# A change to a kernel

A Trainium2 kernel in raw Bass for eight cores. Each change is traced through the code before it is run; then its result is given, and at the end why.

## The inputs

From the reference program:

~~~python
D_MODEL = 2048
BATCH = 4
SEQ = 4096
DEPTH = 1
D_MIX = D_MODEL
D_GLA = D_MIX // 2
D_SWA = D_MIX - D_GLA
GLA_HEADS = 4
GLA_DK = D_GLA // 2 // GLA_HEADS
GLA_DV = D_GLA // GLA_HEADS
GLA_KW = GLA_HEADS * GLA_DK
GATE_RANK = 16
GATE_TAU = 16.0
GLA_CHUNK = 64
SWA_HEAD_DIM = 64
SWA_Q_HEADS = D_SWA // SWA_HEAD_DIM
SWA_KV_HEADS = 2
SWA_GROUP = SWA_Q_HEADS // SWA_KV_HEADS
SWA_KVW = SWA_KV_HEADS * SWA_HEAD_DIM
WINDOW = 128
D_FF = 4 * D_MODEL
SPLITS = (GLA_KW, GLA_KW, D_GLA, D_GLA, GATE_RANK, D_SWA, SWA_KVW, SWA_KVW)
D_IN = sum(SPLITS)
ALPHA = (2 * DEPTH) ** 0.25
BETA = (8 * DEPTH) ** -0.25
LN_EPS = 1e-5
RMS_EPS = 1e-5
kernel_name = "hybrid_gla_swa_sink_deepnorm"
def setup_inputs(seed: int = 0) -> dict:
    key = jax.random.key(seed)
    ks = jax.random.split(key, 12)
    f32 = jnp.float32
    x = jax.random.normal(ks[0], (BATCH, SEQ, D_MODEL), f32)
    col_scale = np.concatenate([np.full((s,), BETA if i in (2, 6, 7) else 1.0, np.float32)
                                for i, s in enumerate(SPLITS)])
    w_in = jax.random.normal(ks[1], (DEPTH, D_MODEL, D_IN), f32) * (D_MODEL ** -0.5) * jnp.asarray(col_scale)
    w_gk2 = jax.random.normal(ks[2], (DEPTH, GATE_RANK, GLA_KW), f32) * (GATE_RANK ** -0.5)
    b_gk = 0.1 * jax.random.normal(ks[3], (DEPTH, GLA_KW), f32)
    gla_norm_w = 1.0 + 0.02 * jax.random.normal(ks[4], (DEPTH, GLA_DV), f32)
    swa_sinks = 0.5 * jax.random.normal(ks[5], (DEPTH, SWA_Q_HEADS), f32)
    w_out = jax.random.normal(ks[6], (DEPTH, D_MIX, D_MODEL), f32) * (D_MIX ** -0.5) * BETA
    ln1_g = 1.0 + 0.02 * jax.random.normal(ks[7], (DEPTH, D_MODEL), f32)
    ln1_b = 0.02 * jax.random.normal(ks[8], (DEPTH, D_MODEL), f32)
    w_up = jax.random.normal(ks[9], (DEPTH, D_MODEL, D_FF), f32) * (D_MODEL ** -0.5)
    w_down = jax.random.normal(ks[10], (DEPTH, D_FF, D_MODEL), f32) * (D_FF ** -0.5) * BETA
    k2 = jax.random.split(ks[11], 2)
    ln2_g = 1.0 + 0.02 * jax.random.normal(k2[0], (DEPTH, D_MODEL), f32)
    ln2_b = 0.02 * jax.random.normal(k2[1], (DEPTH, D_MODEL), f32)
    return {"x": x, "w_in": w_in, "w_gk2": w_gk2, "b_gk": b_gk, "gla_norm_w": gla_norm_w,
            "swa_sinks": swa_sinks, "w_out": w_out, "ln1_g": ln1_g, "ln1_b": ln1_b,
            "w_up": w_up, "w_down": w_down, "ln2_g": ln2_g, "ln2_b": ln2_b}
~~~

## The kernel

This version passes the check below. Parts that the changes do not touch are left out, as marked.

~~~python
import contextlib
import numpy as np
import concourse.bass as bass
import concourse.mybir as mybir
from concourse.bass_utils import run_bass_kernel_spmd
F32 = mybir.dt.float32
BF16 = mybir.dt.bfloat16
AF = mybir.ActivationFunctionType
ALU = mybir.AluOpType
D = 2048
NTOK = 2048
NT = 1024
# ... lines 13 to 15 left out
RMS_EPS = 1e-5
# ... lines 17 to 27 left out
class Prog:
# ... lines 29 to 69 left out
    def add(self, eng, fn, reads=(), writes=(), stream=None):
# ... lines 71 to 105 left out
        for key, (val, d) in best.items():
# ... lines 107 to 109 left out
            waits.append(d)
# ... lines 111 to 121 left out
    def emit(self, block, sems_eng, sems_stream):
# ... lines 123 to 128 left out
        def run(h, e):
            for op in self.ops[e]:
                for d in op.waits:
                    sem = sems_stream[d.stream] if d.stream is not None else sems_eng[d.eng]
# ... lines 133 to 152 left out
def drive(main, *lights):
    debt = [0.0 for _ in lights]
    while advance(main):
        for i, (g, rate) in enumerate(lights):
            debt[i] += rate
            while debt[i] >= 1.0:
                debt[i] -= 1.0
                if not advance(g):
                    debt[i] = -1e9
def build_program():
# ... lines 163 to 166 left out
    xT_own = din("xT_own", [16, 128, 2048])
    xT_prev = din("xT_prev", [16, 128, 2048])
    w_kv = din("w_kv", [128, 4608])
    w_qs = din("w_qs", [4, 128, 4096])
    w_gla = din("w_gla", [12, 128, 4096])
# ... lines 172 to 184 left out
    with es:
# ... lines 186 to 188 left out
        XR = [sb(f"xreg{i}", [128, 16384], BF16) for i in range(2)]
        RA = sb("racc", [128, 32768], BF16)
        EX = sb("rext", [128, 8192], BF16)
        EY = sb("rexu", [128, 4096], BF16)
        ident_b = sb("ident_b", [128, 128], BF16)
        ones_b = sb("ones_b", [128, 64], BF16)
        masks_b = sb("masks_b", [128, 4, 128], BF16)
        pat_f = sb("pat_f", [128, 512], F32)
        wgk2_b = sb("wgk2_b", [128, 512], BF16)
        negb = sb("negb", [128, 4], F32)
        normw_bc = sb("normw_bc", [128, 256], F32)
        sinkexp = sb("sinkexp", [128, 8], F32)
        ksT = sb("ksT", [128, 2, 1152], BF16)
        vs = sb("vs", [128, 9, 128], BF16)
        tmpr_t = sb("tmpr", [128, 2, 512], F32)
        S_f = sb("S_f", [128, 4, 256], F32)
        S_b = sb("S_b", [128, 4, 256], BF16)
        negcC = sb("negcC", [128, 4, 8], F32)
        eC = sb("eC", [128, 4, 8], F32)
# ... lines 208 to 212 left out
        def f32v(reg, off, n):
            return reg[:, off:off + 2 * n].bitcast(F32)
        c_f = f32v(RA, 0, 4096).rearrange("p (h t) -> p h t", h=4)
        tmpf = [f32v(RA, 8192 + i * 1024, 512) for i in range(4)]
        qsT = [RA[:, 12288 + i * 4096: 12288 + (i + 1) * 4096].rearrange("p (c t) -> p c t", c=4) for i in range(2)]
        ktT = [RA[:, 20480 + i * 1024: 20480 + (i + 1) * 1024] for i in range(2)]
        qtT = [RA[:, 22528 + i * 1024: 22528 + (i + 1) * 1024] for i in range(2)]
        kd_tok = [RA[:, 24576 + i * 1024: 24576 + (i + 1) * 1024].rearrange("p (t d) -> p t d", d=128) for i in range(2)]
        v_tok = [r.rearrange("p (t e) -> p t e", e=256) for r in (RA[:, 26624:28672], EY[:, 2048:4096])]
        gw = f32v(RA, 28672, 2048).rearrange("p (t e) -> p t e", e=256)
        PT = [EX[:, i * 512:(i + 1) * 512] for i in range(8)]
        swtmp = [f32v(EX, 4096 + i * 1024, 512) for i in range(2)]
        kdT = [EX[:, 6144 + i * 512: 6144 + (i + 1) * 512] for i in range(2)]
        At4 = [EX[:, 7168 + i * 512: 7168 + (i + 1) * 512] for i in range(2)]
        gla_h = [EY[:, 1024 + i * 256:1280 + i * 256] for i in range(4)]
        gkloT = EY[:, 0:1024]
        vsT_h = [tmpr_t[:, i, 0:256].bitcast(BF16) for i in range(2)]
# ... lines 230 to 235 stand in the diff
        acc = [f32v(RA, t * 4096, 2048) for t in range(8)]
        def record(P, wplan):
            T = P.t
            wlog = []
            bank_ctr = [0]
            def next_bank():
                i = bank_ctr[0] % 8
                bank_ctr[0] += 1
                return ps[i]
            small_ctr = [0]
            def next_small(n=1):
                if n > 1 and small_ctr[0] % n:
                    small_ctr[0] += n - small_ctr[0] % n
                i = small_ctr[0] % 64
                small_ctr[0] += n
                return small[:, i:i + n]
            def mm(out, lhsT, rhs, start, stop):
                P.add("pe", lambda h: h.matmul(out, lhsT=lhsT, rhs=rhs, start=start, stop=stop), [lhsT, rhs], [out])
            def tr(out, in_):
                P.add("pe", lambda h: h.transpose(out, in_, ident_b[:]), [in_, ident_b[:]], [out])
            def act(out, in_, func, bias=None, scale=None, accum_out=None):
                kw = {}
                rd = [in_]
                wr = [out]
                if bias is not None:
                    kw["bias"] = bias
                    if not isinstance(bias, float):
                        rd.append(bias)
                if scale is not None:
                    kw["scale"] = scale
                    if not isinstance(scale, float):
                        rd.append(scale)
                if accum_out is not None:
                    kw["accum_out"] = accum_out
                    wr.append(accum_out)
                P.add("act", lambda h: h.activation(out, in_, func, **kw), rd, wr)
            def tt(out, in0, in1, op):
                P.add("dve", lambda h: h.tensor_tensor(out, in0, in1, op), [in0, in1], [out])
            def ts(out, in0, s1, s2, op0, op1):
                rd = [in0] + [s for s in (s1, s2) if s is not None and not isinstance(s, float)]
                P.add("dve", lambda h: h.tensor_scalar(out, in0, s1, s2, op0, op1), rd, [out])
            def stt(out, in0, scalar, in1, op0, op1):
                rd = [in0, in1] + ([] if isinstance(scalar, float) else [scalar])
                P.add("dve", lambda h: h.scalar_tensor_tensor(out, in0, scalar, in1, op0, op1), rd, [out])
            def cp(eng, out, in_):
                if eng == "act":
                    P.add("act", lambda h: h.copy(out, in_), [in_], [out])
                else:
                    P.add(eng, lambda h: h.tensor_copy(out, in_), [in_], [out])
            def memset(out, v):
                P.add("dve", lambda h: h.memset(out, v), [], [out])
            def dma(q, stream, out, in_, reads, writes):
                P.add(q, lambda h: h.dma_start(out=out, in_=in_), reads, writes, stream=stream)
# ... lines 289 to 291 left out
            def alloc_w(j):
                while len(walloc) <= j:
                    _, nk, ncols = wplan[len(walloc)]
# ... lines 295 to 298 left out
                    walloc.append((lo, lo + n))
# ... lines 300 to 308 left out
                    src_ap, nk, ncols = wplan[j]
                    out = w_view(lo, nk, ncols)
                    dma("pool", f"w{j % 6}", out, src_ap.rearrange("p (k n) -> p k n", n=ncols), [], [out])
                    wissued[0] += 1
            def load_w(src_ap, nk, ncols):
                i = len(wlog)
                wlog.append((src_ap, nk, ncols))
                if wplan is None:
                    return i, w_view(0, nk, ncols)
                issue_w()
                assert wissued[0] > i
                return i, w_view(alloc_w(i)[0], nk, ncols)
            def release_w(i):
                if wplan is not None:
# ... lines 323 to 330 stand in the diff
                        xq.append((f"x{half * 4 + kg}", out, piece))
            def issue_x(n):
# ... lines 333 to 353 stand in the diff
                first_own = p == 2
                tok0 = pi * NT
                xT = XV[p % 2]
                mixT = XV[(p + 1) % 2]
                def proj_fm(wv, c0, m, half, bk):
                    for kc in range(16):
                        mm(bk[0:m, :], wv[:, kc, c0:c0 + m], xT[:, kc, half * 512:(half + 1) * 512], kc == 0, kc == 15)
                def proj_tm(wv, c0, n, t, out_ap):
                    for kc in range(16):
                        mm(out_ap, xT[:, kc, t * 128:(t + 1) * 128], wv[:, kc, c0:c0 + n], kc == 0, kc == 15)
                def ks_copies(bk, c0, n):
# ... lines 365 to 426 stand in the diff
                        bkb = next_bank()[:, :].bitcast(BF16)
# ... lines 428 to 445 stand in the diff
                            act(tf[:, j * 128:(j + 1) * 128], c_f[:, h, cj * 128:(cj + 1) * 128], AF.Exp,
                                bias=negcC[:, h, cj:cj + 1], scale=1.0 / 16.0)
                        tt(kdT[half], bk[:, :], tf, ALU.mult)
                    def v_step(tq):
                        bk = next_bank()
                        for j in range(2):
                            proj_tm(wv, 0, 256, tq * 2 + j, bk[:, j * 256:(j + 1) * 256])
                        cp("dve" if tq % 2 else "act", v_tok[hb][:, tq * 2:tq * 2 + 2, :], bk[:, :].rearrange("p (t e) -> p t e", t=2))
                    k_step(0)
                    yield
# ... lines 456 to 485 stand in the diff
                        for j in range(2):
                            proj_tm(wg, 0, 256, tq * 2 + j, bk[:, j * 256:(j + 1) * 256])
                        tf = tmpf[2 + tq % 2]
                        act(tf, bk[:, :], AF.Exp, scale=-1.0)
                        act(tf, tf, AF.Ln, bias=1.0)
                        act(tf, tf, AF.Exp, scale=-1.0)
                        tt(tf, tf, bk[:, :], ALU.mult)
                        tt(gw[:, tq * 2:tq * 2 + 2, :], tf.rearrange("p (t e) -> p t e", t=2),
                           normw_bc[:].unsqueeze(1).to_broadcast([128, 2, 256]), ALU.mult)
                        if tq == 3:
                            release_w(gi)
                        yield
                def gla_chunks(h):
# ... lines 499 to 546 stand in the diff
                        for c in range(4):
                            bk = next_bank()
                            proj_fm(wq2[c // 2][1], (c % 2) * 128, 128, half, bk)
                            cp("dve" if c % 2 else "act", qsT[g][:, c, half * 512:(half + 1) * 512], bk[:, :])
                            if half == 1 and c % 2:
                                release_w(wq2[c // 2][0])
                            yield
                def swa_blocks(g):
                    def st1(b):
                        for pq in range(2):
                            for kb in range(2):
                                bk = next_bank()
                                kcol = (b + kb) * 128
                                mm(bk[:, :], ksT[pq * 64:(pq + 1) * 64, g, kcol:kcol + 128],
                                   qsT[g][pq * 64:(pq + 1) * 64, :, b * 128:(b + 1) * 128], True, True)
                                mi = 1 if kb == 1 else (3 if (first_own and b == 0) else 2)
                                pt = PT[(b % 2) * 4 + pq * 2 + kb]
                                act(pt, bk[:, :], AF.Exp, scale=0.125)
                                ptv = pt.rearrange("p (c t) -> p c t", c=4)
                                tt(ptv, ptv, masks_b[:, mi, :].unsqueeze(1).to_broadcast([128, 4, 128]), ALU.mult)
                    def st2(b):
                        bn_ = next_bank()
                        bd_ = next_bank()
                        for pq in range(2):
                            for kb in range(2):
                                mm(bn_[pq * 64:(pq + 1) * 64, :], vs[:, b + kb, g * 64:(g + 1) * 64],
                                   PT[(b % 2) * 4 + pq * 2 + kb], kb == 0, kb == 1)
                        for pq in range(2):
                            for kb in range(2):
                                mm(bd_[pq * 64:(pq + 1) * 64, :], ones_b[:, :], PT[(b % 2) * 4 + pq * 2 + kb], kb == 0, kb == 1)
                        sw = swtmp[b % 2]
                        tt(sw.rearrange("p (c t) -> p c t", c=4), bd_[:, :].rearrange("p (c t) -> p c t", c=4),
                           sinkexp[:, g * 4:(g + 1) * 4].unsqueeze(2).to_broadcast([128, 4, 128]), ALU.add)
                        act(sw, sw, AF.Ln)
                        act(sw, sw, AF.Exp, scale=-1.0)
                        tt(mixT[:, 8 + 4 * g: 12 + 4 * g, b * 128:(b + 1) * 128],
                           bn_[:, :].rearrange("p (c t) -> p c t", c=4), sw.rearrange("p (c t) -> p c t", c=4), ALU.mult)
                    st1(0)
                    yield
                    for b in range(8):
                        if b + 1 < 8:
                            st1(b + 1)
                            yield
                        st2(b)
                        yield
                def carry():
                    for g in range(2):
# ... lines 594 to 615 stand in the diff
                old = chain(*late)
                late.clear()
                drive(misc(), (old, 1.0))
                drive(old)
                def load_res(t):
                    dma("sp", f"z{t}", acc[t], x_own[tok0 + t * 128: tok0 + (t + 1) * 128, :], [], [acc[t]])
                drive(swa_proj(0))
                b0, b1 = swa_blocks(0), swa_blocks(1)
                g0, g1, g2, g3 = [gla_chunks(h) for h in range(4)]
                drive(gla_proj(0), (b0, 0.75))
                drive(gla_proj(1), (b0, 0.4), (g0, 1.0))
                drive(g0)
                drive(gla_proj(2), (b0, 0.3), (g1, 1.0))
                drive(g1)
                drive(b0)
                drive(gla_proj(3), (g2, 1.0))
                drive(g2)
# ... lines 633 to 643 left out
                drive(qs1)
                drive(g3)
                wo = {}
                wov = {}
                for q in range(4):
                    for kh in range(2):
                        if q < 2:
                            wo[q, kh], wov[q, kh] = load_w(w_out[q * 2 + kh], 8, 512)
                        else:
                            lo = (q - 2) * 8192 + kh * 4096
                            out = XR[p % 2][:, lo:lo + 4096].rearrange("p (k n) -> p k n", n=512)
                            dma("pool", f"wo{q * 2 + kh}", out, w_out[q * 2 + kh].rearrange("p (k n) -> p k n", n=512), [], [out])
                            wov[q, kh] = out
                def op_unit(q, t):
                    bk = next_bank()
                    for kc in range(16):
                        mm(bk[:, :], mixT[:, kc, t * 128:(t + 1) * 128], wov[q, kc // 8][:, kc % 8, :], kc == 0, kc == 15)
                    zq = acc[t][:, q * 512:(q + 1) * 512]
                    stt(zq, zq, ALPHA, bk[:, :], ALU.mult, ALU.add)
                    P.add("dve", lambda hh, o=bnst[:, t, q, :], i=zq: hh.bn_stats(o, i), [zq], [bnst[:, t, q, :]])
                def stats(t):
                    mv = next_small(2)
                    st = bnst[:, t].rearrange("p a b -> p (a b)")
                    P.add("dve", lambda hh, o=mv, i=st: hh.bn_aggr(o, i), [st], [mv])
                    ln_ = next_small()
                    act(ln_, mv[:, 1:2], AF.Ln, bias=LN_EPS)
                    rs = next_small()
                    act(rs, ln_, AF.Exp, scale=-0.5)
                    return mv[:, 0:1], rs
                def centre(t, mu):
                    stt(acc[t], acc[t], mu, gbc, ALU.subtract, ALU.mult)
                def rescale(t, rs):
                    stt(acc[t], acc[t], rs, bbc, ALU.mult, ALU.add)
# ... lines 677 to 679 left out
                def to_x1T(t):
                    xb = x1b[t % 2]
                    for g8 in range(2):
                        bkb = next_bank()[:, :].bitcast(BF16)
                        for j in range(8):
                            dc = g8 * 8 + j
                            tr(bkb[:, j * 128:(j + 1) * 128], xb[:, dc * 128:(dc + 1) * 128])
                        cp("act", mixT[:, g8 * 8:(g8 + 1) * 8, t * 128:(t + 1) * 128],
                           bkb.rearrange("p (k t) -> p k t", k=8))
                def ln1(t):
                    mu, rs = stats(t)
                    centre(t, mu)
                    rescale(t, rs)
                    act(x1b[t % 2], acc[t], AF.Copy)
                    yield
                    yield
                    to_x1T(t)
                    yield
                def ln2(t):
                    mu, rs = stats(t)
# ... lines 700 to 713 left out
                for q in range(4):
                    for t in range(4):
# ... lines 716 to 726 left out
                        if q == 3:
                            lns.append(ln1(t))
                for q in range(2):
# ... lines 730 to 732 left out
                    release_w(wo[q, 0])
                    release_w(wo[q, 1])
                for t in range(4, 8):
# ... lines 736 to 738 left out
                    lns.append(ln1(t))
                hdn = XV[p % 2]
                def up_unit(wv, fcl, fc, half):
                    bk = next_bank()
                    for kc in range(16):
                        mm(bk[:, :], wv[:, kc, fcl * 128:(fcl + 1) * 128], mixT[:, kc, half * 512:(half + 1) * 512], kc == 0, kc == 15)
                    tf = tmpr[half]
                    act(tf, bk[:, :], AF.Relu)
                    tt(hdn[:, fc, half * 512:(half + 1) * 512], tf, tf, ALU.mult)
                def up_w(s, u):
                    return load_w(w_up[s * 8 + u], 16, 256)
                for s in range(4):
                    u0 = 0
                    if s == 0:
                        u0 = 3
                        first = [up_w(0, u) for u in range(u0)]
                        for half in range(2):
                            for u in range(u0):
# ... lines 757 to 761 left out
                                if half == 1:
                                    release_w(first[u][0])
                    for u in range(u0, 8):
                        wi, wv = up_w(s, u)
# ... lines 766 to 768 left out
                        release_w(wi)
                    if s == 0:
                        load_affine(1)
                    if s == 3 and pi == 0:
                        queue_xT(xT_own, 1, (p + 1) % 2)
                    def down_unit(q, t, wd):
                        bk = next_bank()
                        for fc in range(16):
                            mm(bk[:, :], hdn[:, fc, t * 128:(t + 1) * 128], wd[fc // 8][1][:, fc % 8, :], fc == 0, fc == 15)
                        zq = acc[t][:, q * 512:(q + 1) * 512]
                        if s == 0:
                            stt(zq, zq, ALPHA, bk[:, :], ALU.mult, ALU.add)
                        else:
                            tt(zq, zq, bk[:, :], ALU.add)
                        if s == 3:
                            P.add("dve", lambda hh, o=bnst[:, t, q, :], i=zq: hh.bn_stats(o, i), [zq], [bnst[:, t, q, :]])
                    def down_w(q):
                        return [load_w(w_down[s * 8 + q * 2 + fh], 8, 512) for fh in range(2)]
                    rows = s == 3 and pi == 1
                    for q in range(2 if rows else 4):
                        wd = down_w(q)
                        issue_x(2)
                        for t in range(8):
                            down_unit(q, t, wd)
                            if s == 3 and q == 3:
                                g = ln2(t)
                                advance(g)
                                lns.append(g)
                                if t % 3:
                                    late_step()
                        release_w(wd[0][0])
                        release_w(wd[1][0])
                    if rows:
                        wds = [down_w(q) for q in (2, 3)]
                        for t in range(8):
                            for i in range(2):
                                down_unit(2 + i, t, wds[i])
                            drive(ln2(t))
                        for wd in wds:
# ... lines 808 to 814 stand in the diff
        plan = record(Prog(), None)
        P = Prog()
        record(P, plan)
        for s in P.streams:
            sems_stream[s] = es.enter_context(nc.semaphore(f"sem_{s}"))
        block = es.enter_context(nc.Block())
        P.emit(block, sems_eng, sems_stream)
    return nc
def host_layout(x, w_in, w_gk2, b_gk, gla_norm_w, swa_sinks, w_out, ln1_g, ln1_b, w_up, w_down, ln2_g, ln2_b):
    f = np.float32
    w = np.asarray(w_in[0], f)
    qg, kg, vg, gg = w[:, 0:512], w[:, 512:1024], w[:, 1024:2048], w[:, 2048:3072]
    gk = w[:, 3072:3088]
    qs, ks, vsw = w[:, 3088:4112], w[:, 4112:4240], w[:, 4240:4368]
# ... lines 829 to 831 left out
    w_kv = tiles(np.concatenate([ks, vsw], axis=1), 16, 256)[0]
# ... lines 833 to 840 left out
    w_gla = np.concatenate(gla, axis=0)
# ... lines 842 to 856 left out
    common = {
        "w_kv": np.concatenate([w_kv, w_gk1.reshape(128, 512)], axis=1),
        "w_qs": tiles(qs, 16, 256),
        "w_gla": w_gla,
# ... lines 861 to 873 left out
    def pieces(rows):
        return np.ascontiguousarray(rows.reshape(4, 512, 4, 4, 128).transpose(0, 2, 4, 3, 1).reshape(16, 128, 2048))
    for c in range(8):
        b, half = c // 2, c % 2
# ... lines 878 to 880 left out
        m["xT_own"] = pieces(own)
        m["xT_prev"] = pieces(xs[b, 0:NTOK]) if half == 1 else np.zeros((16, 128, 2048), f)
        prev0 = prev if half == 1 else np.zeros((128, 128), f)
        m["masks"] = np.ascontiguousarray(np.concatenate([causal, cur, prev, prev0], axis=1))
        in_maps.append(m)
# ... lines 886 to 894 left out
        b, half = c // 2, c % 2
        out[b, half * NTOK:(half + 1) * NTOK] = res.results[c]["y"]
    return out
~~~

## The check

Each version is built for the chip and then run in the instruction-level simulator with its race detector on. The run must end, and the outputs must be finite and agree with the reference within bounds. A version can fail by a data race, a semaphore race, a deadlock, NaN or inf, wrong values, a read of memory that it has not written, or a refusal by the build. The simulator fills memory that was never written with NaN and refuses most reads of bytes that still belong to an earlier tile. The race detector takes semaphore waits and drains, with what follows from them, as order. Queue order serves between TensorE's matmuls and transposes, except in the row-tile case below; on another engine it does not order a compute instruction's write after an earlier compute instruction's read, whatever the distance. It also counts as data races, when nothing orders them, two engines on one PSUM bank and 32-partition quadrant, reads included; two matmuls from different row tiles of one tiling mode into one bank and quadrant; and two Pool instructions in which different Q7 cores both read or both write the same 16 partitions, the cores being counted from each operand's start partition. A wait on an engine's compute instruction covers its earlier compute instructions. Most reads of SBUF or PSUM bytes last written under another tensor's name are refused, padding included.

## Change 1, to the kernel above

~~~diff
--- before.py
+++ after.py
@@ -230,6 +230,11 @@
         junk = tmpr_t[:, 0, 0:128].bitcast(BF16)
         tmpr = [tmpr_t[:, i, :] for i in range(2)]
         x1b = [EY[:, i * 2048:(i + 1) * 2048] for i in range(2)]
+        x_tok = RA[:, 12288:28672].rearrange("p (t e) -> p t e", e=2048)
+        kd_all = RA[:, 28672:32768].rearrange("p (t e) -> p t e", e=512)
+        kd_tmp = [EY[:, 1024 + i * 512:1536 + i * 512] for i in range(4)]
+        m_late = f32v(XR[1], 0, 8192).rearrange("p (k e) -> p k e", e=512)
+        m_all = EX[:, :].rearrange("p (k e) -> p k e", e=512)
         gbc = f32v(EX, 0, 2048)
         bbc = f32v(EX, 4096, 2048)
         XV = [XR[i][:, :].rearrange("p (k t) -> p k t", k=16) for i in range(2)]
@@ -323,8 +328,8 @@
                     wrel.add(i)
                     issue_w()
             xq = []
-            def queue_xT(src, pi, reg):
-                for half in range(2):
+            def queue_xT(src, pi, reg, halves=(0, 1)):
+                for half in halves:
                     for kg in range(4):
                         out = XV[reg][:, kg * 4:(kg + 1) * 4, half * 512:(half + 1) * 512]
                         piece = src[pi * 8 + half * 4 + kg].rearrange("p (k t) -> p k t", k=4)
@@ -333,21 +338,18 @@
                 for _ in range(min(n, len(xq))):
                     s, out, in_ = xq.pop(0)
                     dma("pool", s, out, in_, [], [out])
-            queue_xT(xT_prev, 0, 0)
-            issue_x(4)
+            queue_xT(xT_prev, 1, 1, (1, 0))
             dma("pool", "c0", wgk2_b[:], w_gk2, [], [wgk2_b[:]])
             dma("pool", "c1", ident_b[:], ident_in, [], [ident_b[:]])
             dma("sp", "c2", negb[:], b_gk, [], [negb[:]])
             dma("sp", "c3", pat_f[:], scanpat, [], [pat_f[:]])
             dma("sp", "c4", normw_bc[:], normw.partition_broadcast(128), [], [normw_bc[:]])
             dma("sp", "c5", sinkexp[:], sinks, [], [sinkexp[:]])
-            memset(S_f[:], 0.0)
-            memset(S_b[:], 0.0)
             memset(ones_b[:], 1.0)
-            memset(ksT[:], 0.0)
-            memset(vs[:], 0.0)
             ts(negb[:], negb[:], -1.0, None, ALU.mult, ALU.bypass)
             late = []
+            prev_w = []
+            prev_k = []
             def do_pass(p):
                 full = p >= 2
                 pi = p % 2
@@ -365,62 +367,93 @@
                     for g in range(2):
                         for d in range(2):
                             cp("dve" if g == d else "act", ksT[d * 64:(d + 1) * 64, g, c0:c0 + n], bk[g * 64:(g + 1) * 64, 0:n])
+                def gk_unit(wg1, half):
+                    hs = slice(half * 512, (half + 1) * 512)
+                    bk = next_bank()
+                    for j in range(4):
+                        for i in range(4):
+                            mm(bk[32 * i:32 * (i + 1), :], wg1[:, 4 * i + j, :], xT[:, 4 * i + j, hs], j == 0, j == 3)
+                    cp("act", gkloT[:, hs], bk[:, :])
+                def decay_unit(half):
+                    hs = slice(half * 512, (half + 1) * 512)
+                    for h in range(4):
+                        bk = next_bank()
+                        mm(bk[:, :], wgk2_b[:, h * 128:(h + 1) * 128], gkloT[:, hs], True, True)
+                        tf = tmpf[(h * 2 + half) % 4]
+                        act(tf, bk[:, :], AF.Exp, bias=negb[:, h:h + 1], scale=-1.0)
+                        act(tf, tf, AF.Ln, bias=1.0)
+                        P.add("dve", lambda hh, o=c_f[:, h, hs], d0=pat_f[:, :], d1=tf:
+                              hh.tensor_tensor_scan(o, d0, d1, 0.0, ALU.mult, ALU.add), [pat_f[:, :], tf],
+                              [c_f[:, h, hs]])
                 def misc():
-                    need = full or pi == 1
-                    if need:
-                        w1i, wall = load_w(w_kv, 1, 4608)
-                        w1 = wall[:, 0, 0:4096].rearrange("p (k n) -> p k n", n=256)
-                        wg1 = wall[:, 0, 4096:4608].rearrange("p (k n) -> p k n", n=32)
-                    else:
-                        w1i, wg1 = load_w(w_kv[:, 4096:4608], 16, 32)
+                    w1i, wall = load_w(w_kv, 1, 4608)
+                    w1 = wall[:, 0, 0:4096].rearrange("p (k n) -> p k n", n=256)
+                    wg1 = wall[:, 0, 4096:4608].rearrange("p (k n) -> p k n", n=32)
                     issue_x(8)
                     for half in range(2):
-                        hs = slice(half * 512, (half + 1) * 512)
+                        gk_unit(wg1, half)
+                        bv = next_bank()
+                        proj_fm(w1, 128, 128, half, bv)
+                        cp("dve", vsT_h[half], bv[:, :])
+                        yield
+                        decay_unit(half)
+                        yield
                         bk = next_bank()
+                        proj_fm(w1, 0, 128, half, bk)
+                        ks_copies(bk, 128 + half * 512, 512)
+                        yield
+                        bkb = next_bank()[:, :].bitcast(BF16)
                         for j in range(4):
-                            for i in range(4):
-                                mm(bk[32 * i:32 * (i + 1), :], wg1[:, 4 * i + j, :], xT[:, 4 * i + j, hs], j == 0, j == 3)
-                        cp("act", gkloT[:, hs], bk[:, :])
-                        if not full:
-                            yield
-                        if full:
-                            bv = next_bank()
-                            proj_fm(w1, 128, 128, half, bv)
-                            cp("dve", vsT_h[half], bv[:, :])
-                            yield
-                        elif pi == 1 and half == 1:
-                            bk = next_bank()
-                            for kc in range(16):
-                                mm(bk[:, 0:128], w1[:, kc, 0:128], xT[:, kc, 896:1024], kc == 0, kc == 15)
-                            ks_copies(bk, 1024, 128)
-                            bk = next_bank()
-                            proj_tm(w1, 128, 128, 7, bk[:, 0:128])
-                            cp("act", vs[:, 8, :], bk[:, 0:128])
-                            yield
-                        for h in range(4):
-                            bk = next_bank()
-                            mm(bk[:, :], wgk2_b[:, h * 128:(h + 1) * 128], gkloT[:, hs], True, True)
-                            tf = tmpf[(h * 2 + half) % 4]
-                            act(tf, bk[:, :], AF.Exp, bias=negb[:, h:h + 1], scale=-1.0)
-                            act(tf, tf, AF.Ln, bias=1.0)
-                            P.add("dve", lambda hh, o=c_f[:, h, hs], d0=pat_f[:, :], d1=tf:
-                                  hh.tensor_tensor_scan(o, d0, d1, 0.0, ALU.mult, ALU.add), [pat_f[:, :], tf],
-                                  [c_f[:, h, hs]])
-                        if full:
-                            yield
-                            bk = next_bank()
-                            proj_fm(w1, 0, 128, half, bk)
-                            ks_copies(bk, 128 + half * 512, 512)
-                            yield
-                            bkb = next_bank()[:, :].bitcast(BF16)
-                            for j in range(4):
-                                tr(bkb[:, j * 128:(j + 1) * 128], vsT_h[half][:, j * 128:(j + 1) * 128])
-                            cp("act", vs[:, 1 + half * 4: 5 + half * 4, :], bkb[:, 0:512].rearrange("p (t e) -> p t e", t=4))
+                            tr(bkb[:, j * 128:(j + 1) * 128], vsT_h[half][:, j * 128:(j + 1) * 128])
+                        cp("act", vs[:, 1 + half * 4: 5 + half * 4, :], bkb[:, 0:512].rearrange("p (t e) -> p t e", t=4))
                         yield
                     release_w(w1i)
                     ts(negcC[:].rearrange("p h c -> p (h c)"),
                        c_f.rearrange("p h (c t) -> p (h c) t", t=128)[:, :, 127], -1.0 / 16.0, None, ALU.mult, ALU.bypass)
                     act(eC[:].rearrange("p h c -> p (h c)"), negcC[:].rearrange("p h c -> p (h c)"), AF.Exp)
+                def x_rows(half, kg2):
+                    for tq in range(4):
+                        t = half * 4 + tq
+                        bkb = next_bank()[:, :].bitcast(BF16)
+                        for j in range(8):
+                            tr(bkb[:, j * 128:(j + 1) * 128], xT[:, kg2 * 8 + j, t * 128:(t + 1) * 128])
+                        cp("act" if tq % 2 else "dve", x_tok[:, t, kg2 * 1024:(kg2 + 1) * 1024], bkb)
+                def suffix_unit(half):
+                    ts(negcC[:, :, half * 4:half * 4 + 4],
+                       c_f.rearrange("p h (c t) -> p h c t", t=128)[:, :, half * 4:half * 4 + 4, 127],
+                       -1.0 / 16.0, None, ALU.mult, ALU.bypass)
+                    for j in range(half * 4 + 3, half * 4 - 1, -1):
+                        if j < 7:
+                            tt(negcC[:, :, j], negcC[:, :, j], negcC[:, :, j + 1], ALU.add)
+                        elif pi == 0:
+                            tt(negcC[:, :, j], negcC[:, :, j], eC[:, :, 0], ALU.add)
+                def k_late(half, wks):
+                    def rows(h):
+                        bkb = next_bank()[:, :].bitcast(BF16)
+                        for j in range(4):
+                            tr(bkb[:, j * 128:(j + 1) * 128], kd_tmp[h][:, j * 128:(j + 1) * 128])
+                        cp("dve" if h % 2 else "act", kd_all[:, half * 4:(half + 1) * 4, h * 128:(h + 1) * 128],
+                           bkb[:, 0:512].rearrange("p (t d) -> p t d", t=4))
+                    for h in range(4):
+                        bk = next_bank()
+                        proj_fm(wks[h][1], 0, 128, half, bk)
+                        tf = tmpf[h]
+                        for j in range(4):
+                            cj = half * 4 + j
+                            act(tf[:, j * 128:(j + 1) * 128], c_f[:, h, cj * 128:(cj + 1) * 128], AF.Exp,
+                                bias=negcC[:, h, cj:cj + 1], scale=1.0 / 16.0)
+                        tt(kd_tmp[h], bk[:, :], tf, ALU.mult)
+                        if h:
+                            rows(h - 1)
+                    rows(3)
+                def m_unit(dc):
+                    bk = next_bank()
+                    for t in range(8):
+                        mm(bk[:, :], x_tok[:, t, dc * 128:(dc + 1) * 128], kd_all[:, t, :], t == 0, t == 7)
+                    if pi == 1:
+                        cp("act" if dc % 2 else "dve", m_late[:, dc, :], bk[:, :])
+                    else:
+                        tt(m_all[:, dc, :], m_late[:, dc, :], bk[:, :], ALU.add)
                 def gla_proj(h):
                     hb = h % 2
                     def kd_transposes(half):
@@ -428,18 +461,14 @@
                         for j in range(4):
                             tr(bkb[:, j * 128:(j + 1) * 128], kdT[half][:, j * 128:(j + 1) * 128])
                         cp("act", kd_tok[hb][:, half * 4:(half + 1) * 4, :], bkb[:, 0:512].rearrange("p (t d) -> p t d", t=4))
-                    if full:
-                        ki, wkq = load_w(w_gla[h * 3], 32, 128)
-                        wk, wq = wkq[:, 0:16], wkq[:, 16:32]
-                    else:
-                        ki, wk = load_w(w_gla[h * 3][:, 0:2048], 16, 128)
+                    ki, wkq = load_w(w_gla[h * 3], 32, 128)
+                    wk, wq = wkq[:, 0:16], wkq[:, 16:32]
                     def k_step(half):
                         bk = next_bank()
                         proj_fm(wk, 0, 128, half, bk)
-                        if full:
-                            tf = tmpf[half]
-                            act(tf, c_f[:, h, half * 512:(half + 1) * 512], AF.Exp, scale=1.0 / 16.0)
-                            tt(ktT[hb][:, half * 512:(half + 1) * 512], bk[:, :], tf, ALU.mult)
+                        tf = tmpf[half]
+                        act(tf, c_f[:, h, half * 512:(half + 1) * 512], AF.Exp, scale=1.0 / 16.0)
+                        tt(ktT[hb][:, half * 512:(half + 1) * 512], bk[:, :], tf, ALU.mult)
                         tf = tmpf[2 + half]
                         for j in range(4):
                             cj = half * 4 + j
@@ -456,30 +485,23 @@
                     k_step(1)
                     kd_transposes(0)
                     yield
-                    if full:
-                        for half in range(2):
-                            bk = next_bank()
-                            proj_fm(wq, 0, 128, half, bk)
-                            tf = tmpf[half]
-                            act(tf, c_f[:, h, half * 512:(half + 1) * 512], AF.Exp, scale=-1.0 / 16.0)
-                            stt(qtT[hb][:, half * 512:(half + 1) * 512], bk[:, :], 128.0 ** -0.5, tf, ALU.mult, ALU.mult)
-                            if half == 0:
-                                kd_transposes(1)
-                            else:
-                                release_w(ki)
-                            yield
-                    else:
-                        release_w(ki)
+                    for half in range(2):
+                        bk = next_bank()
+                        proj_fm(wq, 0, 128, half, bk)
+                        tf = tmpf[half]
+                        act(tf, c_f[:, h, half * 512:(half + 1) * 512], AF.Exp, scale=-1.0 / 16.0)
+                        stt(qtT[hb][:, half * 512:(half + 1) * 512], bk[:, :], 128.0 ** -0.5, tf, ALU.mult, ALU.mult)
+                        if half == 0:
+                            kd_transposes(1)
+                        else:
+                            release_w(ki)
+                        yield
                     vi, wv = load_w(w_gla[h * 3 + 1], 16, 256)
                     for tq in range(4):
                         v_step(tq)
-                        if tq == 0 and not full:
-                            kd_transposes(1)
                         if tq == 3:
                             release_w(vi)
                         yield
-                    if not full:
-                        return
                     gi, wg = load_w(w_gla[h * 3 + 2], 16, 256)
                     for tq in range(4):
                         bk = next_bank()
@@ -499,48 +521,42 @@
                     hb = h % 2
                     def chunk(t):
                         half = t // 4
-                        if full:
-                            bo = next_bank()
-                            mm(bo[:, 0:256], At4[half][:, (t % 4) * 128:(t % 4 + 1) * 128], v_tok[hb][:, t, :], True, False)
-                            mm(bo[:, 0:256], qtT[hb][:, t * 128:(t + 1) * 128], S_b[:, h, :], False, True)
+                        bo = next_bank()
+                        mm(bo[:, 0:256], At4[half][:, (t % 4) * 128:(t % 4 + 1) * 128], v_tok[hb][:, t, :], True, False)
+                        mm(bo[:, 0:256], qtT[hb][:, t * 128:(t + 1) * 128], S_b[:, h, :], False, True)
                         bu = next_bank()
                         mm(bu[:, 0:256], kd_tok[hb][:, t, :], v_tok[hb][:, t, :], True, True)
                         stt(S_f[:, h, :], S_f[:, h, :], eC[:, h, t:t + 1], bu[:, 0:256], ALU.mult, ALU.add)
-                        if full:
-                            ss = next_small()
-                            act(junk, bo[:, 0:256], AF.Square, accum_out=ss)
-                            cp("act", S_b[:, h, :], S_f[:, h, :])
-                            ln_ = next_small()
-                            act(ln_, ss, AF.Ln, bias=RMS_EPS, scale=1.0 / 256.0)
-                            rs = next_small()
-                            act(rs, ln_, AF.Exp, scale=-0.5)
-                            stt(gla_h[t % 4], bo[:, 0:256], rs, gw[:, t, :], ALU.mult, ALU.mult)
-                        elif t == 7 and pi == 1:
-                            cp("act", S_b[:, h, :], S_f[:, h, :])
+                        ss = next_small()
+                        act(junk, bo[:, 0:256], AF.Square, accum_out=ss)
+                        cp("act", S_b[:, h, :], S_f[:, h, :])
+                        ln_ = next_small()
+                        act(ln_, ss, AF.Ln, bias=RMS_EPS, scale=1.0 / 256.0)
+                        rs = next_small()
+                        act(rs, ln_, AF.Exp, scale=-0.5)
+                        stt(gla_h[t % 4], bo[:, 0:256], rs, gw[:, t, :], ALU.mult, ALU.mult)
                     def tpose(t):
                         bkb = next_bank()[:, :].bitcast(BF16)
                         for ec in range(2):
                             tr(bkb[:, ec * 128:(ec + 1) * 128], gla_h[t % 4][:, ec * 128:(ec + 1) * 128])
                         cp("act" if t % 2 else "dve", mixT[:, 2 * h:2 * h + 2, t * 128:(t + 1) * 128],
                            bkb[:, 0:256].rearrange("p (e t) -> p e t", e=2))
-                    if full:
-                        for half in range(2):
-                            bk = next_bank()
-                            for j in range(4):
-                                t = half * 4 + j
-                                mm(bk[:, j * 128:(j + 1) * 128], ktT[hb][:, t * 128:(t + 1) * 128],
-                                   qtT[hb][:, t * 128:(t + 1) * 128], True, True)
-                            tt(At4[half].rearrange("p (c t) -> p c t", c=4), bk[:, :].rearrange("p (c t) -> p c t", c=4),
-                               masks_b[:, 0, :].unsqueeze(1).to_broadcast([128, 4, 128]), ALU.mult)
-                        yield
+                    for half in range(2):
+                        bk = next_bank()
+                        for j in range(4):
+                            t = half * 4 + j
+                            mm(bk[:, j * 128:(j + 1) * 128], ktT[hb][:, t * 128:(t + 1) * 128],
+                               qtT[hb][:, t * 128:(t + 1) * 128], True, True)
+                        tt(At4[half].rearrange("p (c t) -> p c t", c=4), bk[:, :].rearrange("p (c t) -> p c t", c=4),
+                           masks_b[:, 0, :].unsqueeze(1).to_broadcast([128, 4, 128]), ALU.mult)
+                    yield
                     for t in range(8):
-                        if full and t:
+                        if t:
                             tpose(t - 1)
                         chunk(t)
                         yield
-                    if full:
-                        tpose(7)
-                        yield
+                    tpose(7)
+                    yield
                 def swa_proj(g):
                     wq2 = [load_w(w_qs[g * 2 + pr], 16, 256) for pr in range(2)]
                     for half in range(2):
@@ -594,22 +610,52 @@
                         cp("dve", ksT[:, g, 0:128], ksT[:, g, 1024:1152])
                     cp("dve", vs[:, 0, :], vs[:, 8, :])
                 if not full:
-                    drive(misc())
-                    if p == 0:
+                    if pi == 1:
+                        prev_w.append(load_w(w_kv[:, 4096:4608], 16, 32))
+                        issue_x(4)
+                        kvi, wkv = load_w(w_kv[:, 0:4096], 16, 256)
+                        prev_k.extend(load_w(w_gla[h * 3][:, 0:2048], 16, 128) for h in range(4))
+                        issue_x(4)
                         dma("pool", "c6", masks_b[:].rearrange("p a b -> p (a b)"), masks, [], [masks_b[:]])
-                    queue_xT(xT_prev if p == 0 else xT_own, 1 - pi, (p + 1) % 2)
-                    last = None
-                    for h in range(4):
-                        issue_x(2)
-                        if last is None:
-                            drive(gla_proj(h))
-                        else:
-                            drive(gla_proj(h), (last, 1.5))
-                            drive(last)
-                        last = gla_chunks(h)
-                    drive(last)
+                        queue_xT(xT_prev, 0, 0, (1, 0))
+                        issue_x(8)
+                    gi, wg1 = prev_w.pop()
+                    for half in (1, 0):
+                        x_rows(half, 0)
+                        gk_unit(wg1, half)
+                        decay_unit(half)
+                        suffix_unit(half)
+                        x_rows(half, 1)
+                        k_late(half, prev_k)
+                        if pi == 1 and half == 1:
+                            bk = next_bank()
+                            for kc in range(16):
+                                mm(bk[:, 0:128], wkv[:, kc, 0:128], xT[:, kc, 896:1024], kc == 0, kc == 15)
+                            ks_copies(bk, 0, 128)
+                            bk = next_bank()
+                            proj_tm(wkv, 128, 128, 7, bk[:, 0:128])
+                            cp("act", vs[:, 0, :], bk[:, 0:128])
+                            release_w(kvi)
+                    release_w(gi)
                     if pi == 1:
-                        carry()
+                        cp("dve", eC[:, :, 0], negcC[:, :, 0])
+                        prev_w.append(load_w(w_kv[:, 4096:4608], 16, 32))
+                    else:
+                        for wi, _ in prev_k:
+                            release_w(wi)
+                        wvs = [load_w(w_gla[h * 3 + 1], 16, 256) for h in range(4)]
+                        queue_xT(xT_own, 0, 0)
+                        issue_x(8)
+                    for dc in range(16):
+                        m_unit(dc)
+                    if pi == 0:
+                        for h in range(4):
+                            bk = next_bank()
+                            for kc in range(16):
+                                mm(bk[:, 0:256], m_all[:, kc, h * 128:(h + 1) * 128], wvs[h][1][:, kc, :], kc == 0, kc == 15)
+                            cp("dve", S_f[:, h, :], bk[:, 0:256])
+                            cp("act", S_b[:, h, :], bk[:, 0:256])
+                            release_w(wvs[h][0])
                     return
                 if first_own:
                     act(sinkexp[:], sinkexp[:], AF.Exp)
@@ -808,7 +854,7 @@
                             release_w(wd[0][0])
                             release_w(wd[1][0])
                 late.extend(lns)
-            for p in range(4):
+            for p in (1, 0, 2, 3):
                 do_pass(p)
             P.add("sp", lambda h: h.nop(), [T("stream", f"y{t}") for t in range(8)], [])
             return wlog
~~~

### Trace

1. The hunks, in order.
- Views: `x_tok` is RA[12288:28672], `kd_all` RA[28672:32768], `kd_tmp` EY[1024:3072], `m_late` all of XR[1] as fp32, `m_all` all of EX.
- `queue_xT` gains `halves`.
- Setup: the first queue becomes `(xT_prev, 1, 1, (1, 0))`. The memsets of `S_f`, `S_b`, `ksT`, `vs` go. `prev_w` and `prev_k` are added.
- `misc` is cut into `gk_unit`/`decay_unit` and keeps only its full form.
- New units: `x_rows`, `suffix_unit`, `k_late`, `m_unit`.
- `gla_proj` and `gla_chunks` lose their non-full arms.
- The non-full pass is rewritten, and the pass order becomes (1, 0, 2, 3).

2. View sizes. `x_tok` has 8*2048 = 16384 elements. `kd_all` has 8*512 = 4096 and ends at 32768. `kd_tmp[3]` ends at 1024+1536+512 = 3072. `m_late` has 16*512 fp32, which is 16384 bf16 slots. `m_all` has 8192. `c_f` is RA[0:8192] and `tmpf` ends at 12288, so nothing live in these passes overlaps. No allocation grows.

3. Who holds XR[1]? Pass 1 has `xT = XV[1]`, and `m_late` overwrites it in `m_unit`. The readers of xT are `x_rows`, `gk_unit`, `k_late` and the kv projections, all recorded before the `dc` loop. The matmuls of `m_unit` read only `x_tok` and `kd_all`. Pass 0 uses XV[0], filled by `queue_xT(xT_prev, 0, 0, (1, 0))`. Then `queue_xT(xT_own, 0, 0)` refills XV[0] after its last reader. Pass 2 has `xT = XV[0]` and `mixT = XV[1]`, with `m_late` dead. These closes need `add` to track reads and writes by bytes, and every new call passes its operands.

4. Removed memsets: is anything read unwritten? `ks_copies(bk, 0, 128)` covers g = 0,1 and d = 0,1, so all 128 partitions of columns 0:128. `vs[:, 0, :]` is copied in pass 1. Pass 2's `misc` writes ksT 128..1151 and vs 1..8. `S_f` and `S_b` are written for h = 0..3 at the end of pass 0, before any chunk. Closed. The key block used to reach column 0 by way of 1024 and `carry()`; now it goes there directly. It comes from tokens 896:1024 of the later previous half, which is what `prev` needs.

5. Decay arithmetic. Half 1 comes first. `suffix_unit(1)` sets j = 4..7 to -C_j/16. In pass 1, j = 7 stays, then 6 adds 7, 5 adds 6, 4 adds 5. Half 0 does j = 3 adding 4, down to 0. `cp("dve", eC[:, :, 0], negcC[:, :, 0])` keeps the total over the late 1024 tokens. In pass 0, j = 7 adds eC[..., 0], so each chunk carries everything after it. The exponent c/16 + negcC is at most 0 up to rounding, so no overflow. eC is next rewritten by `misc` in pass 2. The old recurrence multiplied by the same exponentials, so the algebra agrees.

6. The state product. `m_unit(dc)` sums over t = 0..7 of x_tok[:, t, dc block]^T times kd_all[:, t, :], giving 128 features by 512 columns, exactly one fp32 bank. At dc = 0, 7 and 15 the source ends at 128, 1024 and 2048. Pass 1 stores fp32, pass 0 adds and writes bf16. Then `m_all[:, kc, h*128:...]`^T times wv[:, kc, :], summed over 16 kc, is kd^T X Wv = kd^T v, 128 by 256. Rounding M to bf16 replaces the rounding of v to bf16, an error of the same size. The accumulations remain fp32.

7. Are `x_tok` and `kd_all` complete? `x_rows(half, kg2)` writes t = 4*half..4*half+3 and one 1024-column half; four calls per pass fill it. Eight bf16 transposes of 128 make 2048 B, one bank. `k_late` calls `rows(0..2)` inside its loop and `rows(3)` after it, for both halves. Each kd_tmp[h] is written before its transposes. Closed.

8. Operand rules. DVE `tt` in `m_unit` has one PSUM input. In `k_late` it has `bk` and an SBUF tile. Pool touches no PSUM. All new SBUF pairs start at partition 0. Strided fp32 views of negcC are element aligned.

9. PSUM, two engines on one bank: `cp("dve", S_f[:, h, :], bk[:, 0:256])` and `cp("act", S_b[:, h, :], bk[:, 0:256])` both read one bank on all quadrants. The Trainium skill's PSUM page counts read with read as a collision. Is there an order? `ks_copies` at g = 0 already issues DVE d = 0 and ACT d = 1 on the same bk[0:64], with no data dependence between them, in a version whose detector run was clean. So the tracker must order readers of one bank on different engines. The ordering code is left out, but the printed pattern needs it.

10. Weight ring. Loads 0..5 are 512, 4096 and four of 2048, in all 12800 elements; load 6 (512) ends at 13312. The ring size is left out. The passing code holds four 4096-element loads at once (`wo` for q < 2, and `wds`), so at least 16384. Loads 7..10 are four of 4096, requested after `release_w(gi)` and all of `prev_k` are released. With 16384 they wrap to 0, 4096, 8192, 12288 and fit. Pass 2's 4608 load then goes at 0, two qs loads at 4608 and 8704, and the next wraps to 0, so the later groups of four stay aligned. The assertion `wissued[0] > i` should hold.

11. Shared streams. Load 6 uses `w0` and may be prefetched while load 0 is in flight; the second eight x pieces reuse x0..x7 at once. The Trainium skill's DMA page warns that two DMAs in flight on one semaphore let a wait pass early. Is the second held? The last instruction reads `T("stream", f"y{t}")`, so a stream is itself a tracked resource that a DMA on it writes; a second DMA on it is then a write after write and waits on the Pool queue. The exact lines in `add` are left out. The waited DMAs write fresh memory and depend on nothing later, so Pool cannot block for ever.

12. Queue deadlock elsewhere? Load 7 overlaps loads 0 and 1, so prefetch stops until their release. The `xT_prev` and masks loads do not depend on it. The own x pieces come after the `wvs` loads; these wait for k_late and earlier readers, which need only loads already issued. No cycle shows.

13. Plan consistency. `prev_w` and `prev_k` live inside `record`, so both recordings request the same sequence. `load_w` tuples unpack as (i, view). `late` is empty at pass 2, and chain of nothing ends at once. Pass 2 reads negcC and eC only after `misc` rewrites them.

14. Weighing. The algebra, lifetimes and first writes close. The riskiest access is the early reuse of semaphores x0..x7 and w0, closed by the stream token that the final nop reads; next is the DVE and ACT pair on one bank, closed by the existing `ks_copies` pattern. The residue lies in unprinted tracker lines. The forecast is a pass, with a semaphore race the likeliest miss.

Verdict before the run: it passes the check (chance of passing: 80 in 100).

### Result

The version failed with a data race.

~~~text
PsumBankConflict: PSUM bank conflict (core 0): DVE READ(ps6) and the earlier Activation READ(ps6) both use PSUM bank 6, partitions 0-31, and nothing orders them: the earlier instruction is Activation instruction #136 and engine DVE is only synchronized with Activation instructions through #135.
Prior Instruction I-16400 : ACT TensorCopy out=[dt.bfloat16@S_b_set:[[1024, 128], [1, 256]]] in=[dt.float32@ps6_set:[[512, 128], [1, 256]]] 
Current Instruction I-19361 : DVE TensorCopy out=[dt.float32@S_f_set:[[1024, 128], [1, 256]]] in=[dt.float32@ps6_set:[[512, 128], [1, 256]]]  update:S[sem_dve]++1
~~~

## Trying a fix

The DVE READ of ps6 is `cp("dve", S_f[:, h, :], bk[:, 0:256])`; the earlier Activation READ, #136, is `cp("act", S_b[:, h, :], bk[:, 0:256])`, added right after it. Both take one `bk`, hence one bank and all four quadrants. They write different tensors, so no data dependence joins them; DVE is synchronized only through Activation #135, and ACT ran first. Step 9 named the pair but excused it by `ks_copies`. That pair shares ksT columns, so its order likely comes from write tracking that ignores partitions, not from reader tracking. A repair must leave one reader or add an order. Copying S_b from S_f does both, as the removed pass-1 line did. The change's other printed banks have one reading engine or dependent readers.

~~~diff
--- before.py
+++ after.py
@@ -655,5 +655,5 @@
                                 mm(bk[:, 0:256], m_all[:, kc, h * 128:(h + 1) * 128], wvs[h][1][:, kc, :], kc == 0, kc == 15)
                             cp("dve", S_f[:, h, :], bk[:, 0:256])
-                            cp("act", S_b[:, h, :], bk[:, 0:256])
+                            cp("act", S_b[:, h, :], S_f[:, h, :])
                             release_w(wvs[h][0])
                     return
~~~

Only DVE now reads the bank, and the ACT copy waits for the write of S_f, a dependence the kernel already uses in `chunk`. S_b still receives the bf16 rounding of the same fp32 value, and no space or stream is added. The report lies at the end of pass 0, so a fault in passes 2 and 3, or an error from rounding `m_all` to bf16, could still be hidden. A pass is likely. Chance of passing: 87 in 100.

The patched version passed the check.

The run bears out that the bank was the fault, and the check found nothing hidden behind it; the patched version was not run on a chip. The patch cures: DVE is the bank's only reader. It gives up the two copies reading independently. The passing run reported no conflict on the bank that `ks_copies` reads; which edge orders its two readers is inferred, because the ordering lines of `add` are left out.

## Why change 1 failed

The deciding rule is in the check's text and the Trainium skill's PSUM page: two engines on one bank and quadrant conflict, reads included. Before the change `S_b` was copied from `S_f`, so DVE alone read the bank of the state update. On a chip the values could come out wrong when the reads overlap in time: that page measures such reads as raising `PSUM_COLLISION`, and colliding readers mostly get wrong data. This kernel on a chip: not run.

The trace in hindsight. Step 9 found the exact pair and the rule, then closed it falsely: "So the tracker must order readers of one bank on different engines." It assumed that whatever kept `ks_copies` clean also covers the new pair, and did not compare outputs: there the copies sharing quadrants write the same columns, while `S_f` and `S_b` share nothing.

The printed code also showed the safe habit: in `chunk`, the ACT Square of `bo` and the DVE `stt` on `bo` are joined through `ss`, `ln_` and `rs`.

Step 14 repeats the error by calling the pair closed. Its other worry, a semaphore race on x0..x7 or w0 from step 11, was not reported for the patched version, which leaves those loads alone; step 11's account of the stream token was inference.

To carry over. When a change lets two engines access the same 32-partition quadrant of one PSUM bank, reads included, name the data dependence or wait that orders the two accesses. A clean older pair protects the new one only if its ordering edge, such as a shared output range, exists there too.
